# A change to a kernel

A Trainium2 kernel in raw Bass. Each change is traced through the code before it is run; then its result is given, and at the end why.

## The inputs

From the reference program:

~~~python
D_MODEL = 1024
BATCH = 1
SEQ = 1024
DEPTH = 1
SSM_GROUP = 16
SSM_GROUPS = 32
SSM_WIDTH = SSM_GROUP * SSM_GROUPS
SSM_STATE = 64
HEAD_DIM = 64
HEADS_PER_GROUP = 8
ATTN_PATTERNS = ((128, 1), (512, 4), (2048, 16))
N_ATTN_GROUPS = 3
ATTN_WIDTH = HEADS_PER_GROUP * HEAD_DIM
QKV_WIDTH = N_ATTN_GROUPS * ATTN_WIDTH
QBLK = 128
IN_WIDTH = SSM_WIDTH + 3 * QKV_WIDTH + 2 * D_MODEL
SPLIT_POINTS = (SSM_WIDTH, SSM_WIDTH + QKV_WIDTH, SSM_WIDTH + 2 * QKV_WIDTH,
                SSM_WIDTH + 3 * QKV_WIDTH, SSM_WIDTH + 3 * QKV_WIDTH + D_MODEL)
N_EXPERTS = 64
TOP_K = 8
N_EXPERT_GROUPS = 8
TOPK_GROUPS = 4
EXPERT_HIDDEN = 256
SHARED_HIDDEN = 256
ROUTED_SCALE = 2.5
DISPATCH_BLK = 128
LN_EPS = 1e-5
DEEPNORM_ALPHA = (2 * DEPTH) ** 0.25
DEEPNORM_BETA = (8 * DEPTH) ** -0.25
kernel_name = "s5_dilated_attn_gated_moe_deepnorm"
~~~

The reference program's inputs, by name, type and shape:

~~~text
x: float32 [1, 1024, 1024]
w_in: float32 [1, 1024, 7168]
b_in: float32 [1, 7168]
ssm_lam_re: float32 [1, 32, 64]
ssm_lam_im: float32 [1, 32, 64]
ssm_log_dt: float32 [1, 32]
ssm_b_re: float32 [1, 32, 64, 16]
ssm_b_im: float32 [1, 32, 64, 16]
ssm_c_re: float32 [1, 32, 16, 64]
ssm_c_im: float32 [1, 32, 16, 64]
ssm_d: float32 [1, 32, 16]
w_glu: float32 [1, 512, 512]
w_br_ssm: float32 [1, 512, 1024]
w_br_attn: float32 [1, 512, 1024]
w_out: float32 [1, 1024, 1024]
ln1_g: float32 [1, 1024]
ln1_b: float32 [1, 1024]
router_w: float32 [1, 1024, 64]
router_bias: float32 [1, 64]
exp_w_gate: float32 [1, 64, 1024, 256]
exp_w_up: float32 [1, 64, 1024, 256]
exp_w_down: float32 [1, 64, 256, 1024]
sh_w_gate: float32 [1, 1024, 256]
sh_w_up: float32 [1, 1024, 256]
sh_w_down: float32 [1, 256, 1024]
ln2_g: float32 [1, 1024]
ln2_b: float32 [1, 1024]
~~~

## The kernel

This version passes the check below. Parts that the changes do not touch are left out, as marked.

~~~python
from contextlib import ExitStack
import numpy as np
import concourse.bass as bass
from concourse import mybir
F32 = mybir.dt.float32
F32R = mybir.dt.float32r
BF16 = mybir.dt.bfloat16
FP16 = mybir.dt.float16
I32 = mybir.dt.int32
ALU = mybir.AluOpType
ACT = mybir.ActivationFunctionType
AX = mybir.AxisListType
P = 128
D = 1024
L = 1024
KD = D // P
NT = L // P
SSM_W, SSM_C, SSM_G, SSM_N = 512, 16, 32, 64
# ... lines 19 to 22 left out
NG, NH, DH = 3, 8, 64
HP = NH // 2
QKV = NG * NH * DH
IN_W = SSM_W + 3 * QKV + 2 * D
C_Q, C_K, C_V, C_GS, C_GA = SSM_W, SSM_W + QKV, SSM_W + 2 * QKV, SSM_W + 3 * QKV, SSM_W + 3 * QKV + D
NB_COL = IN_W // P
ROW = DH + 2
NE, EH = 64, 256
# ... lines 31 to 39 left out
        self.eng, self.sem, self.base, self.n = eng, sem, 0, 0
# ... lines 41 to 49 left out
        self.before, self.n, self.per_turn = self.base + self.n, 0, per_turn
# ... lines 51 to 54 left out
def mm3(eng, out, lh, ll, rh, rl, first, last):
    eng.matmul(out, lh, rh, start=first, stop=False, skip_group_check=True)
    eng.matmul(out, lh, rl, start=False, stop=False, skip_group_check=True)
    return eng.matmul(out, ll, rh, start=False, stop=last, skip_group_check=True)
# ... lines 59 to 66 left out
    def sb(self, name, shape, dt=F32):
        return self.stack.enter_context(self.nc.sbuf_tensor(name, shape, dt))
    def ps(self, name, shape, dt=F32):
        return self.stack.enter_context(self.nc.psum_tensor(name, shape, dt))
    def sem(self, name):
        self.sems.append(self.nc.alloc_semaphore(name))
        return self.sems[-1]
def constants(nc, m):
# ... lines 75 to 81 left out
    def write(pool):
        ch = Chain(pool, chain_sem)
# ... lines 84 to 87 left out
        ch(pool.iota(odd, pattern=[[-1, P]], base=0, channel_multiplier=1, allow_small_or_imprecise_dtypes=True))
# ... lines 89 to 94 left out
        ch(pool.affine_select(out=ident, in_=ident, compare_op=ALU.not_equal, fill=1.0, base=0,
                              pattern=[[-1, P]], channel_multiplier=1))
        ch(pool.affine_select(out=band, in_=band, compare_op=ALU.is_ge, fill=-NEG, base=0,
                              pattern=[[1, 2 * P]], channel_multiplier=-1))
        ch(pool.affine_select(out=pair, in_=pair, compare_op=ALU.is_ge, fill=-NEG, base=0,
                              pattern=[[-1, P]], channel_multiplier=1))
        ch.sync()
        ch(pool.affine_select(out=band, in_=band, compare_op=ALU.is_ge, fill=-NEG, base=P,
                              pattern=[[-1, 2 * P]], channel_multiplier=1))
        ch.sync()
        pool.sem_inc(c["ready"], 1)
    return c, write
def s5_parameters(pool, sem, t, out):
    ch = Chain(pool, sem)
# ... lines 109 to 161 left out
    pool.sem_inc(t["den_ready"], 1)
# ... lines 163 to 188 left out
def mixer_input(nc, m, cst, io, xT_hi, xT_lo, keep, scr):
    with ExitStack() as stack:
# ... lines 191 to 200 stand in the diff
        lam_rows = a.sb("lam_rows", [PAIRS, 3, P])
        dt_rows = a.sb("dt_rows", [PAIRS, 2])
# ... lines 203 to 224 left out
        d_row = a.sb("d_row", [SSM_C, SSM_G, SSM_C])
        ps_x = a.ps("ps_x", [P, 4, 512])
# ... lines 227 to 237 stand in the diff
        staged, turned, copied_u, copied_w = a.sem("s5_staged"), a.sem("s5_turned"), a.sem("s5_ut"), a.sem("s5_wt")
        k_done, k_copied, v_done, v_copied = a.sem("s5_k"), a.sem("s5_kc"), a.sem("s5_v"), a.sem("s5_vc")
# ... lines 240 to 242 left out
        w_d = io["w_in"][0].rearrange("(q k) n -> q k n", k=KD)
        b_row = io["b_in"]
        TURNS = SSM_G // 4
        ps_ut = ps_u[:, 0].rearrange("p a (b c) -> p (a b) c", b=2)
        ps_wt = ps_u[:, 1].rearrange("p a (b c) -> p a b c", b=2)
        ps_k = ps_u[:, 2].rearrange("p a (b c) -> p (a b) c", b=2)
# ... lines 249 to 258 stand in the diff
            fr, fi = (par[n][:, :].unsqueeze(2).broadcast_to((P, PAIRS, SSM_C)) for n in ("fac_re", "fac_im"))
            pb = [prod[j][:, 0:PAIRS * SSM_C].rearrange("p (a c) -> p a c", c=SSM_C) for j in range(2)]
            for part, op in enumerate((ALU.subtract, ALU.add)):
                ch(dve.tensor_tensor(pb[0], b_raw[:, part, :, :], fr, ALU.mult))
                ch.do(dve.tensor_tensor(pb[1], b_raw[:, 1 - part, :, :], fi, ALU.mult))
                ch.do(dve.tensor_tensor(b_bar[:, part, :, :], pb[0], pb[1], op))
        def s5_outputs(dve, ch, step):
            W4 = (P, PAIRS, T + 1, SSM_C)
            pp = [prod[j][:, 0:PAIRS * (T + 1) * SSM_C].rearrange("p (a t c) -> p a t c", t=T + 1, c=SSM_C) for j in range(2)]
            cc = [c_col[:, j, :, :].unsqueeze(2).broadcast_to(W4) for j in range(2)]
            power = [par[n][:, :, :].unsqueeze(3).broadcast_to(W4) for n in ("pow_re", "pow_im")]
            part, step = divmod(step, 3)
            if step < 2:
                if (part, step) == (0, 0):
                    dve.wait_ge(p_copied, N_PAR)
                ch.do(dve.tensor_tensor(pp[step], cc[step], power[(step + part) % 2], ALU.mult))
            elif part == 0:
                ch.do(dve.tensor_tensor(c_pow[:, 0], pp[0], pp[1], ALU.subtract))
            else:
                ch.do(dve.scalar_tensor_tensor(out=c_pow[:, 1], in0=pp[0], scalar=-1.0, in1=pp[1],
                                               op0=ALU.mult, op1=ALU.subtract))
                dve.sem_inc(cpow_ready, 1)
# ... lines 281 to 295 stand in the diff
                sp.dma_start(scr["k_pad"][:, :, 0:KP0], zeros[:, :].unsqueeze(1).broadcast_to((SSM_C, SSM_G, KP0))).then_inc(stored, 16)
                sp.wait_ge(kd_ready, 1)
# ... lines 298 to 300 left out
            def _(pool):
# ... lines 302 to 308 left out
                pool.sem_inc(par_ready, 1)
# ... lines 310 to 314 left out
            def _(pe):
# ... lines 316 to 337 left out
                pe.wait_ge(ld_par, 16 * (2 + 8 + 1))
# ... lines 339 to 356 stand in the diff
                    for g in range(4):
# ... lines 358 to 379 left out
                    ins.then_inc(v_done, 1)
            @block.scalar
            def _(act):
# ... lines 383 to 386 left out
                for j, n in enumerate(("ssm_b_re", "ssm_b_im")):
                    act.dma_start(b_raw[:, j, :, :], io[n][0].rearrange("(a g) n c -> (g n) a c", g=2)).then_inc(ld_par, 16)
                for j, n in enumerate(("ssm_c_re", "ssm_c_im")):
                    for half in range(2):
                        for g in range(2):
                            act.dma_start(c_rows[:, j, half, SSM_N * g:SSM_N * g + SSM_N],
                                          io[n][0, 16 * half + g:16 * half + 16:2].rearrange("a c n -> a c n")).then_inc(ld_par, 16)
                act.dma_start(d_row[:, :, :], io["ssm_d"].rearrange("o g c -> o (g c)").broadcast_to((SSM_C, SSM_G * SSM_C))
                              .rearrange("p (g c) -> p g c", c=SSM_C)).then_inc(ld_par, 16)
                act.dma_start(bias_u[:, :], b_row[:, 0:SSM_W].broadcast_to((P, SSM_W))).then_inc(ld_bias, 16)
                act.wait_ge(ld_dt, 16)
                act.activation(lam_rows[:, 2, :].rearrange("a (g n) -> a g n", g=2),
                               dt_rows[:, :].unsqueeze(2).broadcast_to((PAIRS, 2, SSM_N)), ACT.Copy).then_inc(dt_ready, 1)
                act.wait_ge(p_turned, 1)
                act.activation(keep["bias_T"][:, :], ps_x[:, 2, 0:NB_COL], ACT.Copy).then_inc(lam_copied, 1)
                for j in range(3):
                    act.activation(lam_raw[:, j, :], ps_x[:, 3, 32 * j:32 * j + PAIRS], ACT.Copy).then_inc(lam_copied, 1)
                for n in range(2 * NT):
                    act.wait_ge(x_turned, n + 1)
# ... lines 406 to 412 stand in the diff
                for j in range(4):
                    act.activation(c_col[:, j // 2, 8 * (j % 2):8 * (j % 2) + 8, :],
                                   ps_x[:, 2, P * j:P * j + P].rearrange("p (a c) -> p a c", c=SSM_C), ACT.Copy).then_inc(p_copied, 1)
                for n in range(WR, 2 * KD):
                    split_hi(act, n)
                with act.Fori(0, TURNS) as it:
                    act.wait_ge(turned, it + 1)
                    act.wait_ge(ut_kept, it)
                    act.wait_ge(v_done, it)
                    act.activation(ut_stage[:, :, :], ps_ut, ACT.Copy).then_inc(copied_u, 1)
                    act.activation(wt_stage[:, :, :, :], ps_wt, ACT.Copy).then_inc(copied_w, 1)
                    act.wait_ge(k_done, it + 1)
                    act.activation(k_resp[:, bass.ds(4 * it, 4), :], ps_k[0:SSM_C, :, :], ACT.Copy).then_inc(k_copied, 1)
            @block.vector
            def _(dve):
# ... lines 428 to 435 stand in the diff
                    dve.tensor_tensor(xT_lo[:, 4 * h:4 * h + 4, s:L:NT], ps_x[:, n % 4, :].rearrange("p (k t) -> p k t", k=4),
                                      xT_hi[:, 4 * h:4 * h + 4, s:L:NT].bitcast(F32), ALU.subtract).then_inc(x_lo_made, 1)
# ... lines 438 to 464 stand in the diff
                        dve.wait_ge(turned, it)
                    for j in range(2):
                        for n, (w, part) in enumerate((("re", 0), ("im", 1), ("re", 1), ("im", 0))):
                            power = par["rpow_" + w][:, bass.ds(2 * it + j, 1), :].rearrange("p o s -> p (o s)")
                            ins = dve.tensor_tensor(w_prod[:, n, j, :].rearrange("p (s c) -> p s c", s=T),
                                                    power.unsqueeze(2).broadcast_to((P, T, SSM_C)),
                                                    b_bar[:, part, bass.ds(2 * it + j, 1), :].broadcast_to((P, T, SSM_C)), ALU.mult)
# ... lines 472 to 487 left out
                def keep_states(it):
                    dve.wait_ge(v_done, it + 1)
# ... lines 490 to 496 left out
                ch.end_loop(TURNS - 1)
                keep_states(TURNS - 1)
                dve.wait_ge(k_copied, TURNS)
                eye = ident[0:SSM_C, 0:SSM_C].unsqueeze(1).broadcast_to((SSM_C, SSM_G, SSM_C))
                ch.do(dve.tensor_tensor(d_row[:, :, :], d_row[:, :, :], eye, ALU.mult))
                dve.tensor_tensor(k_resp[:, :, 0:SSM_C], k_resp[:, :, 0:SSM_C], d_row[:, :, :],
                                  ALU.add).then_inc(kd_ready, 1)
# ... lines 504 to 515 stand in the diff
        qk_hi = [a.sb(n + "_w_hi", [P, KD, P], F32R) for n in "qk"]
        qk_lo = [a.sb(n + "_w_lo", [P, KD, P], F32R) for n in "qk"]
# ... lines 518 to 523 left out
        o_stage = a.sb("o_stage", [P, NBLK, 2 * ROW])
        scan_prod = a.sb("scan_prod", [P, 2, 2 * PAIRS])
# ... lines 526 to 532 stand in the diff
        bias_ready, pads_ready = a.sem("q_bias_ready"), a.sem("k_low_pads")
        proj_done, proj_hi, proj_lo, k_twice = a.sem("proj_done"), a.sem("proj_hi"), a.sem("proj_lo"), a.sem("k_twice")
        s_ready, m_ready, p_ready = a.sem("scores_ready"), a.sem("max_ready"), a.sem("probs_ready")
        t_ready = a.sem("turned_ready")
        tc_even, tc_odd = a.sem("probs_T_even"), a.sem("probs_T_odd")
        o_ready, o_evac = a.sem("o_ready"), a.sem("o_evac")
# ... lines 539 to 541 left out
        w_d = io["w_in"][0].rearrange("(q k) n -> q k n", k=KD)
        b_d = io["b_in"]
# ... lines 544 to 549 left out
        def tokens(rows, g, blk):
            if g == 0:
                return rows[:, P * blk:P * blk + P]
            if g == 1:
                nb, r = divmod(blk, 4)
                at = 512 * nb + r
                return rows[:, at:at + 4 * (P - 1) + 1:4]
            return rows[:, blk:L:8]
        def block_cols(g, blk, before=False):
# ... lines 559 to 570 left out
        def unit(w):
            h, u = divmod(w, NU)
            return h, u // 2, u % 2
# ... lines 574 to 581 stand in the diff
        def sp_load_qk(sp, n):
            if n == 1:
                sp.dma_start(k_first, weights_of(1)).then_inc(ld_k0, 16)
                return
            if n == 2:
                sp.wait_ge(qk_lo_made, 1)
            if n > 2:
                sp.wait_ge(qk_lo_made, n)
            sp.dma_start(qk_raw[:, :, :], weights_of(n)).then_inc(ld_qk, 16)
# ... lines 591 to 601 left out
        def sp_turn(sp, h):
            for half in range(2):
# ... lines 604 to 606 left out
                sp.wait_ge(o_evac, NU * h + 8 * (half + 1))
                sp.wait_ge(p_ready, NU * h + 8 * (half + 1))
# ... lines 609 to 611 left out
        def act_split(act, n):
# ... lines 613 to 621 left out
            act.activation(qk_hi[which][:, :, :], raw_of(n), ACT.Copy, scale=1.0 if which else -LO).then_inc(qk_hi_made, 1)
# ... lines 623 to 631 left out
        def pe_project(pe, step, h):
            quarter, part = divmod(step, 4)
            which, half = divmod(quarter, 2)
            if part == 0:
                if half == 0:
                    pe.wait_ge(qk_lo_made, 2 * h + which + 1)
                if 4 * h + quarter >= 2:
                    pe.wait_ge(proj_lo, 2 * (4 * h + quarter - 1))
            for k in (2 * part, 2 * part + 1):
                ins = mm3(pe, ps_p[:, half, :], qk_hi[which][:, k, :], qk_lo[which][:, k, :],
                          xT_hi[:, k, 512 * half:512 * half + 512], xT_lo[:, k, 512 * half:512 * half + 512],
                          k == 0, k == KD - 1)
            if part == 3:
                ins.then_inc(proj_done, 1)
# ... lines 646 to 648 left out
        def act_high(act, h, which, half):
# ... lines 650 to 653 left out
            if h >= 2:
                act.wait_ge(s_ready, NU * (h - 1))
            for h2 in range(2):
                rows = rows_of(h2)
                act.activation(half_out(two[h2][rows, :], g, half), half_in(ps_p[rows, half, :], g), ACT.Identity,
                               bias=bias_of(which, h, rows)).then_inc(proj_hi, 1)
        def dve_low(dve, h, which, half):
            n, g, par = 4 * h + 2 * which + half, h // HP, h % 2
            for h2 in range(2):
# ... lines 663 to 666 left out
                dve.scalar_tensor_tensor(out=half_out(out, g, half), in0=half_in(ps_p[rows, half, :], g), scalar=bias_of(which, h, rows),
                                         in1=half_out(two[rows, :], g, half).bitcast(F32), op0=ALU.add, op1=ALU.subtract).then_inc(proj_lo, 1)
# ... lines 669 to 673 left out
        def pe_score(pe, w):
            h, blk, h2 = unit(w)
            g, par, before = h // HP, h % 2, has_before(h // HP, blk)
# ... lines 677 to 683 stand in the diff
            pe.matmul(out, q, k_two[par][h2][:, block_cols(g, blk, before)], start=True, stop=False)
# ... lines 685 to 691 stand in the diff
            ins.then_inc(t_ready, 1)
        def pe_values(pe, w):
# ... lines 694 to 699 stand in the diff
            for j, kb in enumerate(blocks):
                ins = pe.matmul(ps_o[:, w % 2, 0:DH], probs_T[:, w % 2, P * j:P * j + P],
# ... lines 702 to 720 stand in the diff
            if w % NU % 8 == 0 and h:
                dve.wait_ge(stored[w % NU // 8], 16 * h)
# ... lines 723 to 727 left out
            dve.tensor_tensor_reduce(out=probs[:, w % 2, 0:n], in0=ps_st[:, w % 2, 0:n], in1=mask, scale=1.0, scalar=-4.0 * NEG,
                                     op0=ALU.add, op1=ALU.min, accum_out=o_stage[:, blk, at:at + 1]).then_inc(m_ready, 1)
        def dve_turned(dve, w):
            n = width(w)
            dve.wait_ge(t_ready, w + 1)
            if w >= 2:
                dve.wait_ge(o_ready, w - 1)
            dve.tensor_copy(probs_T[:, 1, 0:n], ps_st[:, 3, 0:n]).then_inc(tc_odd, 1)
        def dve_values(dve, w):
            h, blk, h2 = unit(w)
            dve.wait_ge(o_ready, w + 1)
            dve.tensor_copy(o_stage[:, blk, ROW * h2:ROW * h2 + DH], ps_o[:, w % 2, 0:DH]).then_inc(o_evac, 1)
        def dve_units(dve, g):
            for w in range(GU * g, GU * (g + 1) + 2):
                h, u = divmod(w, NU)
                own = w < GU * (g + 1)
                if own:
                    dve_max(dve, w)
                if GU * g <= w - 1 < GU * (g + 1) and (w - 1) % 2:
                    dve_turned(dve, w - 1)
# ... lines 748 to 759 stand in the diff
            act.wait_ge(m_ready, w + 1)
            act.activation(probs[:, w % 2, 0:n], probs[:, w % 2, 0:n], ACT.Exp, scale=-1.0,
                           bias=o_stage[:, blk, at + 1:at + 2],
                           accum_out=o_stage[:, blk, at:at + 1]).then_inc(p_ready, 1)
        def act_turned(act, w):
            n = width(w)
            act.wait_ge(t_ready, w + 1)
            if w >= 2:
                act.wait_ge(o_ready, w - 1)
            act.activation(probs_T[:, 0, 0:n], ps_st[:, 2, 0:n], ACT.Copy).then_inc(tc_even, 1)
        def act_units(act, g):
            for w in range(GU * g, GU * (g + 1) + 1):
                h, u = divmod(w, NU)
                own = w < GU * (g + 1)
                if own:
                    act_exp(act, w)
                if w - 1 >= GU * g and (w - 1) % 2 == 0:
                    act_turned(act, w - 1)
# ... lines 778 to 802 stand in the diff
                    sp.wait_ge(stored[half], 16 * TURNS)
            @block.tensor
            def _(pe):
# ... lines 806 to 829 stand in the diff
                for n in range(2):
                    act_split(act, n)
                for half in range(2):
                    act_high(act, 0, 0, half)
                act_split(act, 2)
# ... lines 835 to 848 stand in the diff
                b_q = keep["bias_T"][:, C_Q // P:C_Q // P + TURNS]
                dve.tensor_scalar(b_q, b_q, -LO, 0.0, ALU.mult, ALU.add).then_inc(bias_ready, 1)
# ... lines 851 to 855 left out
                for half in range(2):
                    if half == 0:
# ... lines 858 to 874 stand in the diff
                for j in range(2):
# ... lines 876 to 892 left out
def branch_outputs(nc, m, cst, io, keep, scr, ya_hi, ya_lo, y_tok):
    with ExitStack() as stack:
# ... lines 895 to 914 left out
        TURNS = SSM_G // 4
        with nc.Block() as block:
# ... lines 917 to 935 left out
            def _(pe):
# ... lines 937 to 944 left out
                for it in range(TURNS):
                    if it % (TURNS // 2) == 0:
                        pe.wait_ge(ld_c[2 * it // TURNS], 16 * 2)
                        pe.wait_ge(ld_k[2 * it // TURNS], 16 * T)
# ... lines 949 to 964 left out
            def _(act):
                for s in range(NT + 2):
# ... lines 967 to 979 left out
                    if s >= 2:
                        n = s - 2
                        act.wait_ge(ya_turned, n + 1)
                        act.activation(ya_hi[:, :, n:L:NT], ps_a[:, n % 2, :].rearrange("p (c t) -> p c t", c=4), ACT.Copy).then_inc(ya_hi_made, 1)
# ... lines 984 to 1034 left out
def gated_ssm(nc, m, cst, io, y_tok, y_T, y_hi, y_lo):
    with ExitStack() as stack:
        a = Memory(nc, stack)
        sig = y_tok.rearrange("p s c -> p (s c)").rearrange("p (k t) -> p k t", k=4)
        w_raw = a.sb("glu_raw", [P, 4, SSM_W])
        w_hi, w_lo = a.sb("glu_hi", [P, 4, SSM_W], F32R), a.sb("glu_lo", [P, 4, SSM_W], F32R)
        ps = a.ps("ps_glu", [P, 4, 512])
        ps_z = a.ps("ps_z", [P, 2, 512])
        ld, w_hi_made, w_lo_made = a.sem("ld_glu"), a.sem("glu_hi_made"), a.sem("glu_lo_made")
# ... lines 1044 to 1048 left out
        bank = lambda s: ps[:, s % 4, :].rearrange("p (c t) -> p c t", c=4)
# ... lines 1050 to 1108 left out
def merge(nc, m, cst, io, xT_hi, xT_lo, y2, ya, keep, merged):
    with ExitStack() as stack:
# ... lines 1111 to 1119 left out
        bias = a.sb("m_bias", [P, 2])
# ... lines 1121 to 1132 left out
        half = lambda h: slice(512 * h, 512 * h + 512)
# ... lines 1134 to 1136 left out
        def split_lo(dve, w, n):
            dve.wait_ge(hi_made[w], n)
            dve.tensor_tensor(lo[w][:, :, :], raw[w][:, :, :], hi[w][:, :, :].bitcast(F32), ALU.subtract).then_inc(lo_made[w], 1)
# ... lines 1140 to 1244 left out
        act.activation(self.rows(s), self.rows(s), ACT.Identity, bias=self.agg[:, s, 5:6], scale=self.agg[:, s, 4:5]).then_inc(self.normal, 1)
# ... lines 1246 to 1251 left out
def output_projection(nc, m, cst, io, merged, scr):
    with ExitStack() as stack:
        a = Memory(nc, stack)
        m_hi, m_lo = a.sb("m_hi", [P, KD, L], F32R), a.sb("m_lo", [P, KD, L], F32R)
        w_raw = a.sb("wo_raw", [P, 2, D])
        w_hi, w_lo = a.sb("wo_hi", [P, KD, D], F32R), a.sb("wo_lo", [P, KD, D], F32R)
# ... lines 1258 to 1260 left out
        ld_w, ld_x = [a.sem("ld_wo0"), a.sem("ld_wo1")], a.sem("ld_wox")
# ... lines 1262 to 1265 left out
        w_d = io["w_out"][0].rearrange("(j p) n -> p j n", p=P)
# ... lines 1267 to 1339 left out
def route_and_share(nc, m, cst, io, scr, tab):
    with ExitStack() as stack:
        a = Memory(nc, stack)
        xT_hi, xT_lo = a.sb("x1T_hi", [P, KD, L], F32R), a.sb("x1T_lo", [P, KD, L], F32R)
# ... lines 1344 to 1358 left out
        bias = a.sb("rt_bias", [P, NE])
# ... lines 1360 to 1398 left out
        with nc.Block() as block:
# ... lines 1400 to 1555 left out
            def _(dve):
                ch = Chain(dve, dve_sem)
                tt, ts = dve.tensor_tensor, dve.tensor_scalar
                def split_lo(o, r, hh, n):
                    dve.wait_ge(w_hi_made, n)
                    tt(o[:, :, :], r, hh[:, :, :].bitcast(F32), ALU.subtract).then_inc(w_lo_made, 1)
# ... lines 1562 to 1653 left out
def experts(nc, m, cst, io, scr, tab):
    with ExitStack() as stack:
# ... lines 1656 to 1701 left out
        with nc.Block() as block:
# ... lines 1703 to 1722 left out
            def _(pool):
# ... lines 1724 to 1748 left out
                def turn(n, j, ahead1, ahead2, pair):
# ... lines 1750 to 1772 left out
            def _(pe):
# ... lines 1774 to 1791 left out
                def turn(n, j, ahead1, ahead2, pair):
# ... lines 1793 to 1833 left out
            def _(act):
# ... lines 1835 to 1847 left out
                def turn(n, j, ahead1, ahead2, pair):
# ... lines 1849 to 1891 left out
            def _(dve):
# ... lines 1893 to 1895 left out
                def split_lo(n, w, j, piece):
                    dve.wait_ge(hi_made, 6 * n + 2 * w + piece + 1)
                    cols = slice(1024 * piece, 1024 * piece + 1024)
                    tt(lo[j][w][:, cols], raw[j][w][:, cols], hi[j][w][:, cols].bitcast(F32), ALU.subtract).then_inc(lo_made, 1)
# ... lines 1900 to 1933 left out
                def turn(n, j, ahead1, ahead2):
# ... lines 1935 to 2014 left out
def hybrid_layer(nc, io, scr, out):
    with ExitStack() as stack:
        m = Memory(nc, stack)
        cst, cst["write"] = constants(nc, m)
        with ExitStack() as mixer:
# ... lines 2020 to 2025 left out
            with ExitStack() as branches:
                b = Memory(nc, branches)
                xT_hi, xT_lo = b.sb("xT_hi", [P, KD, L], F32R), b.sb("xT_lo", [P, KD, L], F32R)
# ... lines 2029 to 2043 left out
def kernel(**inputs):
# ... lines 2045 to 2048 left out
    for name, value in inputs.items():
        arr = np.ascontiguousarray(value)
        arrays["in_" + name] = arr
        io[name] = nc.dram_tensor("in_" + name, arr.shape, mybir.dt.from_np(arr.dtype), kind="ExternalInput").ap()
# ... lines 2053 to 2061 left out
~~~

## The check

Each version is built for the chip and then run in the instruction-level simulator with its race detector on. The run must end, and the outputs must be finite and agree with the reference within bounds. A version can fail by a data race, a semaphore race, a deadlock, NaN or inf, wrong values, a read of memory that it has not written, or a refusal by the build. The simulator fills memory that was never written with NaN and refuses most reads of bytes that still belong to an earlier tile.

## Change 1, to the kernel above

~~~diff
--- before.py
+++ after.py
@@ -191,10 +191,10 @@
         a = Memory(nc, stack)
         XR = 2
         x_tok = a.sb("x_tok", [P, XR, D])
-        w_raw = a.sb("u_w_raw", [P, KD, 256])
-        WR = 4
-        w_hi = a.sb("u_w_hi", [P, WR, 256], F32R)
-        w_lo = a.sb("u_w_lo", [P, WR, 256], F32R)
+        RAW, WR = 4, 2
+        w_raw = a.sb("u_w_raw", [P, RAW, SSM_W])
+        w_hi = a.sb("u_w_hi", [P, WR, SSM_W], F32R)
+        w_lo = a.sb("u_w_lo", [P, WR, SSM_W], F32R)
         bias_u = a.sb("bias_u", [P, SSM_W])
         bias_rows = a.sb("bias_rows", [NB_COL, P])
         u_tok = keep["u_tok"]
@@ -227,11 +227,12 @@
         ps_u = a.ps("ps_u", [P, NT // 2, 2, 256])
         ld_x = [a.sem(f"ld_x{j}") for j in range(XR)]
         ld_dt, dt_ready, ld_lam, lam_copied = (a.sem(n) for n in ("ld_dt", "dt_ready", "ld_lam", "lam_copied"))
-        ld_w, ld_par, ld_bias = a.sem("ld_uw"), a.sem("ld_par"), a.sem("ld_bias")
+        ld_w = [a.sem(f"ld_uw{j}") for j in range(RAW)]
+        ld_par, ld_bias = a.sem("ld_par"), a.sem("ld_bias")
         x_turned, x_hi_made, x_lo_made = a.sem("x_turned"), a.sem("x_hi_made"), a.sem("x_lo_made")
         p_turned, p_copied = a.sem("p_turned"), a.sem("p_copied")
         w_hi_made, w_lo_made, w_used = a.sem("uw_hi_made"), a.sem("uw_lo_made"), a.sem("uw_used")
-        u_evac = a.sem("u_evac")
+        u_done, u_evac = a.sem("u_done"), a.sem("u_evac")
         den_ready, rden_ready, par_ready = a.sem("den_ready"), a.sem("rden_ready"), a.sem("par_ready")
         pool_ch, dve_ch = a.sem("mi_pool_ch"), a.sem("mi_dve_ch")
         cpow_ready, zero_ready = a.sem("cpow_ready"), a.sem("zero_ready")
@@ -249,10 +250,13 @@
         ps_v = ps_u[:, 3].rearrange("p a (b c) -> p a b c", b=2)
         N_PAR = 4
         def split_hi(act, n):
-            act.wait_ge(ld_w, 16 * (n // KD + 1))
-            if n >= WR:
-                act.wait_ge(w_used, n - WR + 1)
-            act.activation(w_hi[:, n % WR, :], w_raw[:, n % KD, :], ACT.Copy).then_inc(w_hi_made, 1)
+            act.wait_ge(ld_w[n % RAW], 16 * (n // RAW + 1))
+            half, k = divmod(n - WR, KD)
+            if k == KD - 1 and half >= 0:
+                act.wait_ge(u_done, 4 * (half + 1))
+            elif half >= 0:
+                act.wait_ge(w_used, (KD - 1) * half + k + 1)
+            act.activation(w_hi[:, n % WR, :], w_raw[:, n % RAW, :], ACT.Copy).then_inc(w_hi_made, 1)
         def s5_inputs(dve, ch):
             dve.wait_ge(par_ready, 1)
             dve.wait_ge(ld_par, 16 * (2 + 8 + 1))
@@ -281,15 +285,18 @@
         with nc.Block() as block:
             @block.sync
             def _(sp):
+                def load_w(n):
+                    if n >= RAW:
+                        sp.wait_ge(w_lo_made, n - RAW + 1)
+                    sp.dma_start(w_raw[:, n % RAW, :], w_d[:, n % KD, 0:SSM_W]).then_inc(ld_w[n % RAW], 16)
                 for s in range(NT):
                     if s >= XR:
                         sp.wait_ge(x_turned, 2 * (s - XR + 1))
                     sp.dma_start(x_tok[:, s % XR, :], x_d[:, s, :]).then_inc(ld_x[s % XR], 16)
-                    if s == 0:
-                        sp.dma_start(w_raw[:, :, :], w_d[:, :, 0:256]).then_inc(ld_w, 16)
-                sp.wait_ge(w_hi_made, KD)
-                sp.wait_ge(w_lo_made, KD)
-                sp.dma_start(w_raw[:, :, :], w_d[:, :, 256:512]).then_inc(ld_w, 16)
+                    if s < RAW:
+                        load_w(s)
+                for n in range(RAW, 2 * KD):
+                    load_w(n)
                 sp.wait_ge(cpow_ready, 1)
                 sp.dma_start(scr["c_pow"], c_pow[:, :, :, :, :].rearrange("p a b c d -> p (a b c d)")).then_inc(stored, 16)
                 sp.wait_ge(zero_ready, 1)
@@ -339,18 +346,19 @@
                 for j in range(4):
                     ins = pe.transpose(ps_x[:, 2, P * j:P * j + P], c_rows[:, j // 2, j % 2, :], ident[:, :])
                 ins.then_inc(p_turned, 1)
-                for half in range(2):
-                    if half:
-                        pe.wait_ge(u_evac, NT)
-                    for k in range(KD):
-                        n = half * KD + k
-                        pe.wait_ge(w_hi_made, n + 1)
-                        pe.wait_ge(w_lo_made, n + 1)
-                        for s in range(NT):
-                            ins = mm3(pe, ps_u[:, s // 2, s % 2, :], xT_hi[:, k, s:L:NT], xT_lo[:, k, s:L:NT],
-                                      w_hi[:, n % WR, :], w_lo[:, n % WR, :], k == 0 and s % 2 == 0, k == KD - 1)
-                        ins.then_inc(w_used, 1)
-                pe.wait_ge(u_evac, 2 * NT)
+                for n in range(2 * KD):
+                    half, k = divmod(n, KD)
+                    pe.wait_ge(w_lo_made, n + 1)
+                    for s in range(4 * half, 4 * half + 4):
+                        if half and k == 0:
+                            pe.wait_ge(u_evac, s - 3)
+                        ins = mm3(pe, ps_u[:, s % 4, :, :].rearrange("p a b -> p (a b)"), xT_hi[:, k, s:L:NT], xT_lo[:, k, s:L:NT],
+                                  w_hi[:, n % WR, :], w_lo[:, n % WR, :], k == 0, k == KD - 1)
+                        if k == KD - 1:
+                            ins.then_inc(u_done, 1)
+                        elif s % 4 == 3:
+                            ins.then_inc(w_used, 1)
+                pe.wait_ge(u_evac, NT)
                 pe.wait_ge(cpow_ready, 1)
                 with pe.Fori(0, TURNS) as it:
                     pe.wait_ge(staged, it + 1)
@@ -406,7 +414,7 @@
                     s, h = n // 2, n % 2
                     act.activation(xT_hi[:, 4 * h:4 * h + 4, s:L:NT],
                                    ps_x[:, n % 4, :].rearrange("p (k t) -> p k t", k=4), ACT.Copy).then_inc(x_hi_made, 1)
-                    if n == 1:
+                    if n == 3:
                         for k in range(WR):
                             split_hi(act, k)
                 act.wait_ge(p_turned, 2)
@@ -428,8 +436,12 @@
                 ch = Chain(dve, dve_ch)
                 def split_lo(n):
                     dve.wait_ge(w_hi_made, n + 1)
-                    dve.tensor_tensor(w_lo[:, n % WR, :], w_raw[:, n % KD, :], w_hi[:, n % WR, :].bitcast(F32),
+                    dve.tensor_tensor(w_lo[:, n % WR, :], w_raw[:, n % RAW, :], w_hi[:, n % WR, :].bitcast(F32),
                                       ALU.subtract).then_inc(w_lo_made, 1)
+                def evacuate(s):
+                    dve.wait_ge(u_done, s + 1)
+                    dve.tensor_tensor(u_tok[:, s, :], ps_u[:, s % 4, :, :].rearrange("p a b -> p (a b)"), bias_u[:, :],
+                                      ALU.add).then_inc(u_evac, 1)
                 for n in range(2 * NT):
                     dve.wait_ge(x_hi_made, n + 1)
                     s, h = n // 2, n % 2
@@ -438,27 +450,27 @@
                     if n == 4:
                         for k in range(WR):
                             split_lo(k)
-                for n in range(WR, KD):
+                for n in range(WR, 2 * KD):
+                    if n == KD + 1:
+                        dve.wait_ge(ld_bias, 16)
+                        for s in range(2):
+                            evacuate(s)
                     split_lo(n)
-                    if n == WR:
+                    if n == KD - 3:
                         dve.wait_ge(den_ready, 1)
                         dve.reciprocal(rden[:, :], scratch[:, 11, :]).then_inc(rden_ready, 1)
-                dve.wait_ge(ld_bias, 16)
-                for half in range(2):
-                    dve.wait_ge(w_used, KD * (half + 1))
-                    for s in range(NT):
-                        dve.tensor_tensor(u_tok[:, s, 256 * half:256 * half + 256], ps_u[:, s // 2, s % 2, :],
-                                          bias_u[:, 256 * half:256 * half + 256], ALU.add).then_inc(u_evac, 1)
-                    if half == 0:
-                        for n in range(KD, 2 * KD):
-                            split_lo(n)
-                            if n == KD + 3:
-                                s5_inputs(dve, ch)
-                            if n > KD + 3:
-                                s5_outputs(dve, ch, n - KD - 4)
-                        for step in (4, 5):
-                            s5_outputs(dve, ch, step)
-                dve.wait_ge(u_evac, 2 * NT)
+                    if n == KD + 1:
+                        for s in range(2, 4):
+                            evacuate(s)
+                    if n == KD + 3:
+                        s5_inputs(dve, ch)
+                    if n > KD + 3:
+                        s5_outputs(dve, ch, n - KD - 4)
+                for step in (4, 5):
+                    s5_outputs(dve, ch, step)
+                for s in range(4, NT):
+                    evacuate(s)
+                dve.wait_ge(u_evac, NT)
                 dve.wait_ge(zero_ready, 2)
                 def stage(it, first=False):
                     if not first:
@@ -504,12 +516,12 @@
 def attention(nc, m, cst, io, xT_hi, xT_lo, keep, scr):
     with ExitStack() as stack:
         a = Memory(nc, stack)
-        WR = 3
+        RAW, WR = 3, 2
         NBLK, NU, TURNS = 8, 16, NG * HP
         GU = NU * HP
-        w_raw = a.sb("v_w_raw", [P, KD, 256])
-        w_hi = a.sb("v_w_hi", [P, WR, 256], F32R)
-        w_lo = a.sb("v_w_lo", [P, WR, 256], F32R)
+        w_raw = a.sb("v_w_raw", [P, RAW, 512])
+        w_hi = a.sb("v_w_hi", [P, WR, 512], F32R)
+        w_lo = a.sb("v_w_lo", [P, WR, 512], F32R)
         bias_v = a.sb("bias_v", [P, 512])
         v_cur = keep["u_tok"]
         qk_raw = a.sb("qk_w_raw", [P, KD, P])
@@ -526,7 +538,7 @@
         ps_st = a.ps("ps_st", [P, 4, 512])
         ps_o = a.ps("ps_o", [P, 2, 512])
         ps_p = a.ps("ps_p", [P, 2, 512])
-        ld_vw, ld_bv = a.sem("ld_vw"), a.sem("ld_bv")
+        ld_vw, ld_bv, v_done = [a.sem(f"ld_vw{j}") for j in range(RAW)], a.sem("ld_bv"), a.sem("v_done")
         ld_qk, ld_k0 = a.sem("ld_qkw"), a.sem("ld_k0w")
         vw_hi_made, vw_lo_made, vw_used, v_evac = a.sem("vw_hi_made"), a.sem("vw_lo_made"), a.sem("vw_used"), a.sem("v_evac")
         qk_hi_made, qk_lo_made = a.sem("qkw_hi_made"), a.sem("qkw_lo_made")
@@ -574,8 +586,59 @@
         def width(w):
             h, blk, h2 = unit(w)
             return 256 if has_before(h // HP, blk) else P
-        def sp_load_v(sp, g, half):
-            sp.dma_start(w_raw[:, :, :], w_d[:, :, C_V + 512 * g + 256 * half:C_V + 512 * g + 256 * half + 256]).then_inc(ld_vw, 16)
+        def sp_load_v(sp, n):
+            g, k = n // (2 * KD), n % KD
+            if n >= RAW:
+                sp.wait_ge(vw_lo_made, n - RAW + 1)
+            sp.dma_start(w_raw[:, n % RAW, :], w_d[:, k, C_V + 512 * g:C_V + 512 * g + 512]).then_inc(ld_vw[n % RAW], 16)
+        def sp_load_bias(sp, g):
+            if g:
+                sp.wait_ge(v_evac, NBLK * g)
+            sp.dma_start(bias_v[:, :], b_d[:, C_V + 512 * g:C_V + 512 * g + 512].broadcast_to((P, 512))).then_inc(ld_bv, 16)
+        def act_split_v(act, n):
+            act.wait_ge(ld_vw[n % RAW], 16 * (n // RAW + 1))
+            half, k = divmod(n - WR, KD)
+            if k == KD - 1 and half >= 0:
+                act.wait_ge(v_done, 4 * (half + 1))
+            elif half >= 0:
+                act.wait_ge(vw_used, (KD - 1) * half + k + 1)
+            act.activation(w_hi[:, n % WR, :], w_raw[:, n % RAW, :], ACT.Copy).then_inc(vw_hi_made, 1)
+        def dve_split_v(dve, n):
+            dve.wait_ge(vw_hi_made, n + 1)
+            dve.tensor_tensor(w_lo[:, n % WR, :], w_raw[:, n % RAW, :], w_hi[:, n % WR, :].bitcast(F32),
+                              ALU.subtract).then_inc(vw_lo_made, 1)
+        def dve_evacuate_v(dve, g, blk):
+            dve.wait_ge(v_done, NBLK * g + blk + 1)
+            if blk == 0:
+                dve.wait_ge(ld_bv, 16 * (g + 1))
+                if g:
+                    dve.wait_ge(o_ready, GU * g)
+            dve.tensor_tensor(v_cur[:, blk, :], ps_st[:, blk % 4, :], bias_v[:, :], ALU.add).then_inc(v_evac, 1)
+        def pe_v_step(pe, g, half, k, banks):
+            n = 2 * KD * g + KD * half + k
+            pe.wait_ge(vw_lo_made, n + 1)
+            for bank in banks:
+                blk = 4 * half + bank
+                if k == 0 and half:
+                    pe.wait_ge(v_evac, NBLK * g + bank + 1)
+                if k == 0 and not half and g:
+                    if bank < 2:
+                        pe.wait_ge(m_ready, GU * g - 1 + bank)
+                    else:
+                        pe.wait_ge((tc_even, tc_odd)[bank - 2], GU * g // 2)
+                lhs = [tokens(x[:, k, :], g, blk) for x in (xT_hi, xT_lo)]
+                ins = mm3(pe, ps_st[:, bank, :], lhs[0], lhs[1], w_hi[:, n % WR, :], w_lo[:, n % WR, :], k == 0, k == KD - 1)
+                if k == KD - 1:
+                    ins.then_inc(v_done, 1)
+            if banks[-1] == 3 and k < KD - 1:
+                ins.then_inc(vw_used, 1)
+        def pe_values_weights(pe, g):
+            for k in range(2 if g else 0):
+                pe_v_step(pe, g, 0, k, (2, 3))
+            for k in range(2 if g else 0, KD):
+                pe_v_step(pe, g, 0, k, range(4))
+            for k in range(KD):
+                pe_v_step(pe, g, 1, k, range(4))
         def weights_of(n):
             which, h = n % 2, n // 2
             return w_d[:, :, (C_Q, C_K)[which] + P * h:(C_Q, C_K)[which] + P * h + P]
@@ -677,7 +740,9 @@
             if w % NU == 0:
                 pe.wait_ge(proj_lo, 8 * (h + 1))
                 pe.wait_ge(k_twice, 4 * (h + 1))
-            if w >= 2:
+            if w % GU < 2:
+                pe.wait_ge(v_evac, NBLK * g + 5 + w % GU)
+            elif w >= 2:
                 pe.wait_ge(m_ready, w - 1)
             out = ps_st[:, w % 2, 0:width(w)]
             q = q_two[par][h2][:, block_cols(g, blk)]
@@ -685,7 +750,9 @@
             pe.matmul(out, q, k_low[par][h2][:, block_cols(g, blk, before)], start=False, stop=True).then_inc(s_ready, 1)
         def pe_turn_probs(pe, w):
             pe.wait_ge(p_ready, w + 1)
-            if w >= 2:
+            if w % GU < 2:
+                pe.wait_ge(v_evac, NBLK * (w // GU) + 7 + w % GU)
+            elif w >= 2:
                 pe.wait_ge((tc_even, tc_odd)[w % 2], w // 2)
             for j in range(width(w) // P):
                 ins = pe.transpose(ps_st[:, 2 + w % 2, P * j:P * j + P], probs[:, w % 2, P * j:P * j + P], ident[:, :])
@@ -694,6 +761,8 @@
             h, blk, h2 = unit(w)
             g, hp = divmod(h, HP)
             pe.wait_ge((tc_even, tc_odd)[w % 2], w // 2 + 1)
+            if w % GU == 0:
+                pe.wait_ge(v_evac, NBLK * (g + 1))
             if w >= 2:
                 pe.wait_ge(o_evac, w - 1)
             blocks = [block_before(g, blk), blk] if has_before(g, blk) else [blk]
@@ -702,19 +771,30 @@
                                 v_cur[:, kb, P * hp + DH * h2:P * hp + DH * h2 + DH],
                                 start=(j == 0), stop=(j == len(blocks) - 1))
             ins.then_inc(o_ready, 1)
+        EARLY = 3
+        def projected(h, u):
+            turn, step = (h + 2, u + EARLY - NU) if u + EARLY >= NU else (h + 1, u + EARLY)
+            return (turn, step) if turn < TURNS else None
         def pe_units(pe, g):
-            for w in range(GU * g, GU * (g + 1) + 2):
-                if w < GU * (g + 1):
-                    h, u = divmod(w, NU)
-                    pe_score(pe, w)
-                    if h + 1 < TURNS:
-                        steps = (2 * u, 2 * u + 1) if u < 2 else (u + 2,) if u < 14 else ()
-                        for step in steps:
-                            pe_project(pe, step, h + 1)
-                if GU * g <= w - 1 < GU * (g + 1):
+            last = GU * (g + 1)
+            for w in range(GU * g, last):
+                h, u = divmod(w, NU)
+                pe_score(pe, w)
+                if projected(h, u):
+                    turn, step = projected(h, u)
+                    pe_project(pe, step, turn)
+                if w - 1 >= GU * g:
                     pe_turn_probs(pe, w - 1)
                 if w - 2 >= GU * g:
                     pe_values(pe, w - 2)
+            more = g + 1 < NG
+            if more:
+                pe_v_step(pe, g + 1, 0, 0, (0, 1))
+            pe_turn_probs(pe, last - 1)
+            pe_values(pe, last - 2)
+            if more:
+                pe_v_step(pe, g + 1, 0, 1, (0, 1))
+            pe_values(pe, last - 1)
         def dve_max(dve, w):
             h, blk, h2 = unit(w)
             g, n = h // HP, width(w)
@@ -748,12 +828,14 @@
                 if w - 2 >= GU * g:
                     dve_values(dve, w - 2)
                 if own and h + 1 < TURNS:
-                    if u in (3, 7, 11, 15):
+                    if u in (2, 6, 10, 14):
                         dve_low(dve, h + 1, u // 8, u // 4 % 2)
                     if u == 1:
                         dve_split(dve, 2 * h + 3)
                     if u == 9 and h + 2 < TURNS:
                         dve_split(dve, 2 * h + 4)
+                if own and h % HP == HP - 1 and h + 1 < TURNS and u in (5, 8):
+                    dve_split_v(dve, 2 * KD * (g + 1) + u // 8)
         def act_exp(act, w):
             h, blk, h2 = unit(w)
             n, at = width(w), ROW * h2 + DH
@@ -778,25 +860,30 @@
                 if own and h + 1 < TURNS:
                     if u == 0:
                         act_split(act, 2 * h + 3)
-                    if u in (2, 6, 10, 14):
+                    if u in (1, 5, 9, 13):
                         act_high(act, h + 1, u // 8, u // 4 % 2)
                     if u == 8 and h + 2 < TURNS:
                         act_split(act, 2 * h + 4)
+                if own and h % HP == HP - 1 and h + 1 < TURNS and u in (4, 7):
+                    act_split_v(act, 2 * KD * (g + 1) + u // 7)
         with nc.Block() as block:
             @block.sync
             def _(sp):
                 for n in range(2):
                     sp_load_qk(sp, n)
-                sp_load_v(sp, 0, 0)
-                for n in (2, 3):
-                    sp_load_qk(sp, n)
+                sp_load_bias(sp, 0)
+                for n in range(RAW):
+                    sp_load_v(sp, n)
+                sp_load_qk(sp, 2)
                 for g in range(NG):
-                    sp.wait_ge(vw_lo_made, 2 * KD * g + KD)
-                    sp_load_v(sp, g, 1)
-                    sp.wait_ge(v_evac, 8 * g + 4)
+                    for n in range(2 * KD * g + RAW, 2 * KD * (g + 1)):
+                        sp_load_v(sp, n)
+                        if n == RAW:
+                            sp_load_qk(sp, 3)
                     if g + 1 < NG:
-                        sp.wait_ge(vw_lo_made, 2 * KD * (g + 1))
-                        sp_load_v(sp, g + 1, 0)
+                        sp_load_bias(sp, g + 1)
+                        for n in range(2 * KD * (g + 1), 2 * KD * (g + 1) + RAW):
+                            sp_load_v(sp, n)
                     for h in range(HP * g, HP * (g + 1)):
                         sp_turn(sp, h)
                 for half in range(2):
@@ -806,24 +893,10 @@
                 for step in range(16):
                     pe_project(pe, step, 0)
                 for g in range(NG):
-                    for half in range(2):
-                        if g and not half:
-                            pe.wait_ge(v_evac, 8 * g)
-                            pe.wait_ge(m_ready, GU * g)
-                            pe.wait_ge(o_evac, GU * g)
-                            pe.wait_ge(tc_odd, GU * g // 2)
-                            pe.wait_ge(tc_even, GU * g // 2)
-                        for k in range(KD):
-                            n = 2 * KD * g + KD * half + k
-                            pe.wait_ge(vw_lo_made, n + 1)
-                            for blk in range(NBLK):
-                                if half and k == 0 and blk % 2 == 0:
-                                    pe.wait_ge(v_evac, 8 * g + blk // 2 + 1)
-                                lhs = [tokens(x[:, k, :], g, blk) for x in (xT_hi, xT_lo)]
-                                ins = mm3(pe, ps_st[:, blk // 2, 256 * (blk % 2):256 * (blk % 2) + 256], lhs[0], lhs[1],
-                                          w_hi[:, n % WR, :], w_lo[:, n % WR, :], k == 0 and blk % 2 == 0, k == KD - 1)
-                            ins.then_inc(vw_used, 1)
-                    pe.wait_ge(v_evac, 8 * (g + 1))
+                    pe_values_weights(pe, g)
+                    if g == 0:
+                        for step in range(EARLY):
+                            pe_project(pe, step, 1)
                     pe_units(pe, g)
             @block.scalar
             def _(act):
@@ -835,14 +908,8 @@
                 for half in range(2):
                     act_high(act, 0, 1, half)
                 for g in range(NG):
-                    if g:
-                        act.wait_ge(v_evac, 8 * g)
-                    act.dma_start(bias_v[:, :], b_d[:, C_V + 512 * g:C_V + 512 * g + 512].broadcast_to((P, 512))).then_inc(ld_bv, 16)
-                    for n in range(2 * KD * g, 2 * KD * (g + 1)):
-                        act.wait_ge(ld_vw, 16 * (n // KD + 1))
-                        if n >= WR:
-                            act.wait_ge(vw_used, n - WR + 1)
-                        act.activation(w_hi[:, n % WR, :], w_raw[:, n % KD, :], ACT.Copy).then_inc(vw_hi_made, 1)
+                    for n in range(2 * KD * g + (WR if g else 0), 2 * KD * (g + 1)):
+                        act_split_v(act, n)
                     act_units(act, g)
             @block.vector
             def _(dve):
@@ -858,17 +925,18 @@
                         dve.wait_ge(pads_ready, 4)
                     dve_low(dve, 0, 1, half)
                 for g in range(NG):
-                    for half in range(2):
-                        for n in range(2 * KD * g + KD * half, 2 * KD * g + KD * half + KD):
-                            dve.wait_ge(vw_hi_made, n + 1)
-                            dve.tensor_tensor(w_lo[:, n % WR, :], w_raw[:, n % KD, :], w_hi[:, n % WR, :].bitcast(F32),
-                                              ALU.subtract).then_inc(vw_lo_made, 1)
-                        dve.wait_ge(vw_used, 2 * KD * g + KD * (half + 1))
-                        dve.wait_ge(ld_bv, 16 * (g + 1))
-                        bias = bias_v[:, 256 * half:256 * half + 256].unsqueeze(1).broadcast_to((P, 2, 256))
-                        for j in range(4):
-                            dve.tensor_tensor(v_cur[:, 2 * j:2 * j + 2, 256 * half:256 * half + 256],
-                                              ps_st[:, j, :].rearrange("p (b c) -> p b c", b=2), bias, ALU.add).then_inc(v_evac, 1)
+                    first = 2 * KD * g
+                    for n in range(first + (WR if g else 0), first + KD + 1):
+                        dve_split_v(dve, n)
+                    for blk in range(2):
+                        dve_evacuate_v(dve, g, blk)
+                    dve_split_v(dve, first + KD + 1)
+                    for blk in range(2, 4):
+                        dve_evacuate_v(dve, g, blk)
+                    for n in range(first + KD + 2, first + 2 * KD):
+                        dve_split_v(dve, n)
+                    for blk in range(4, NBLK):
+                        dve_evacuate_v(dve, g, blk)
                     dve_units(dve, g)
             @block.gpsimd
             def _(pool):
~~~

### Trace

1. Hunks in order.
- `mixer_input` buffers: `w_raw` [P,4,512], `w_hi`/`w_lo` [P,2,512].
- Semaphores: `ld_w[0..3]`, `u_done`.
- `split_hi`: slots `n%4`, `n%2`; waits on `u_done`/`w_used`.
- SP `load_w(n)`, n = 0..15, slice k = `n%8` of `w_d`.
- PE U projection: four tokens tiles per half, one `ps_u` bank each, 512 columns.
- ACT first splits move to x step 3.
- DVE `split_lo`, new `evacuate(s)`, reordered loop, final wait `u_evac` 8.
- `attention` buffers: `w_raw` [P,3,512], `w_hi`/`w_lo` [P,2,512]; `ld_vw[0..2]`, `v_done`.
- New V helpers on `ps_st` banks 0..3, `v_cur`, `bias_v`.
- `pe_score`, `pe_turn_probs`, `pe_values`: `v_evac` waits.
- `pe_units`: projection steps shifted by 3; early V steps.
- `dve_low` at u = 2,6,10,14; `act_high` at 1,5,9,13; early V splits.
- SP, PE, ACT, DVE top loops rewritten.

2. Space and legality. Mixer: 8+4+4 KiB before and after. Attention: 8+3+3 before, 6+4+4 after. Each new matmul writes 512 fp32 columns; the Trainium skill, PSUM — Partial Sum Buffer, allows one 2 KiB bank per matmul and one PSUM tensor input per VectorE instruction, and both evacuations have exactly one. Each bank now holds one group, opened with `k == 0`.

3. Mixer counts. PE adds `w_used` once for n = 0..6 and 8..14, `u_done` four times at n = 7 and 15. Can `split_hi(n)` overwrite slot `n%2` early? n=0,1: `divmod` gives half −1, no wait. n=2: `w_used` 1 (PE n=0). n=9: (0,7), `u_done` 4 (PE n=7). n=10: (1,0), `w_used` 8 (PE n=8). n=15: (1,5), 13 (PE n=13). The Trainium skill, TensorE: Matmul & The Clock Gate, states that matmuls complete in program order, so the increment on the last one covers the step. `split_lo(n)` follows through `w_hi_made`. `load_w(n)` waits `w_lo_made` n−3, that is `split_lo(n-4)`, which itself followed the ACT read; one DMA per `ld_w` slot is in flight. The dropped PE wait on `w_hi_made` is implied by `w_lo_made`.

4. Mixer banks and cycles. PE n=8 reopens bank `s%4` behind `u_evac` s−3 = 1..4. DVE order: `split_lo(8)`, evacuate 0,1, `split_lo(9)` (needs `u_done` 4, from PE n=7, which needs only `w_lo_made` 8), evacuate 2,3, `split_lo(10)` (needs PE n=8, needing `u_evac` 4, already issued). No cycle. `ld_bias` is awaited before the first evacuation. `u_evac` ends at 8, which PE and DVE both await before `ps_ut` and `u_tok` are reused. The PE wait for `xT_lo` lies in lines left out.

5. V counts. `vw_used` gains 7 per half, `v_done` 4 per half. `act_split_v(16)`: `divmod(14,8)` = (1,6), `vw_used` 14, PE n=14. n=17: (1,7), `v_done` 8. n=18: (2,0), `vw_used` 15, given only when `banks[-1] == 3`, the (2,3) call for n=16, issued after its (0,1) call. n=19: 16. n=47: (5,5), 41? Recount: 7·5+5+1 = 41; PE n=45 is half 5, k=5, giving 35+6 = 41, matching. Loads run 0–2, 3–15, 16–18, 19–31, 32–34, 35–47, each once, so `16*(n//3+1)` on `ld_vw[n%3]` is right. `u // 7` at u=4,7 and `u // 8` at u=5,8 give 0,1; the top loops then start at first+2.

6. Removed group-start waits. GU = 64. The early step on bank 0 waits `m_ready` 63 (`dve_max(62)` reads bank 0), bank 1 waits 64 (`dve_max(63)`). Banks 2 and 3 wait `tc_even` 32 (`act_turned(62)`) and `tc_odd` 32 (`dve_turned(63)`). The dropped `o_evac` wait guarded `ps_o`, which V does not touch; `pe_values(64)` keeps `o_evac` 63. `pe_turn_probs(63)` writes bank 3 and `pe_values` writes `ps_o` while V groups are open in banks 0,1 only, so no written-bits are cleared under them. Half 1 reopens a bank behind `v_evac` 8g+bank+1.

7. After V. `pe_score` at w%64 = 0,1 waits `v_evac` 8g+5, 8g+6: blocks 4,5, banks 0,1. `pe_turn_probs` waits 8g+7, 8g+8: blocks 6,7, banks 2,3. `pe_values(64g)` waits 8(g+1), all of `v_cur`. Could `v_cur` be overwritten under the previous group's reads? `dve.wait_ge(o_ready, GU * g)` at block 0 prevents it. `bias_v` for g+1 is loaded behind `v_evac` 8(g+1) and read behind `ld_bv` 16(g+1).

8. Projection timing. In turn h, u = 0..12 runs steps 3..15 of h+1, u = 13..15 steps 0..2 of h+2; turn 1's steps 0..2 are issued before `pe_units(0)`; h=10, u≥13 yields none. Quarters end at u = 0,4,8,12; `act_high` at 1,5,9,13 maps to (0,0),(0,1),(1,0),(1,1), `dve_low` one unit later likewise. Step 8 at u=5 needs `qk_lo_made` 2h+4 (`dve_split(2h+3)`, u=1) and the low of quarter 0 (u=2). Step 12 at u=9 needs the low from u=6. Step 0 at u=13 needs `qk_lo_made` 2h+5 (u=9) and `proj_lo` 2(4h+7), quarter 2's low at u=10, which follows `dve_values(8)`, issued by PE at u=10. Every producer sits at an earlier unit. `act_high` still waits `s_ready` 16h. The waits inside `act_split`, `dve_low` and the Pool stream are left out.

9. Boundary cycles. PE after `pe_score(63)`: early step needs `vw_lo_made` 17 (DVE u=5) and `m_ready` 64; `dve_max(63)` comes after `dve_values(60)`, whose PE part is issued. The second early step needs 18 (DVE u=8). Loads 16–18 are issued before `sp_turn(0)`, behind `v_evac` 8 and `vw_lo_made` ≤16, which need no unit. Load 19 follows `sp_turn(3)`, which needs `o_evac` 64; `pe_values(63)` needs no load past 17. At the start, `sp_load_qk(2)` precedes the V loop and `sp_load_qk(3)` waits `qk_lo_made` 3, reached by a split that no printed V wait holds back. DVE's order 8, evac 0,1, 9, evac 2,3, 10 repeats step 4.

10. Weighing. No printed access lacks its wait, all counts agree, and no cycle appears. The riskiest new access is the early V matmul into `ps_st` banks 0,1 while group g's last units are in flight, closed by `pe.wait_ge(m_ready, GU * g - 1 + bank)`. The remaining risk lies in left-out waits tuned to the old timing. The version is expected to pass.

Verdict before the run: it passes the check (chance of passing: 85 in 100).

### Result

The version passed the check. It also gave the right result on a Trainium2 chip.

## Why change 1 passed

A near version failed with a semaphore race:

~~~text
SemaphoreRace: Activation (I-944) waits for semaphore $121 uw_used >= 7, which can be met by PE (I-666) (incremented it to 7) and also by PE (I-680) (incremented it to 8): on hardware the wait may pass after either.
~~~

From that version to this one:

~~~diff
--- before.py
+++ after.py
@@ -252,6 +252,9 @@
         def split_hi(act, n):
             act.wait_ge(ld_w[n % RAW], 16 * (n // RAW + 1))
-            if n >= WR:
-                act.wait_ge(w_used, n - WR + 1)
+            half, k = divmod(n - WR, KD)
+            if k == KD - 1 and half >= 0:
+                act.wait_ge(u_done, 4 * (half + 1))
+            elif half >= 0:
+                act.wait_ge(w_used, (KD - 1) * half + k + 1)
             act.activation(w_hi[:, n % WR, :], w_raw[:, n % RAW, :], ACT.Copy).then_inc(w_hi_made, 1)
         def s5_inputs(dve, ch):
@@ -356,6 +359,4 @@
                         elif s % 4 == 3:
                             ins.then_inc(w_used, 1)
-                    if k == KD - 1:
-                        pe.sem_inc(w_used, 1)
                 pe.wait_ge(u_evac, NT)
                 pe.wait_ge(cpow_ready, 1)
@@ -597,6 +598,9 @@
         def act_split_v(act, n):
             act.wait_ge(ld_vw[n % RAW], 16 * (n // RAW + 1))
-            if n >= WR:
-                act.wait_ge(vw_used, n - WR + 1)
+            half, k = divmod(n - WR, KD)
+            if k == KD - 1 and half >= 0:
+                act.wait_ge(v_done, 4 * (half + 1))
+            elif half >= 0:
+                act.wait_ge(vw_used, (KD - 1) * half + k + 1)
             act.activation(w_hi[:, n % WR, :], w_raw[:, n % RAW, :], ACT.Copy).then_inc(vw_hi_made, 1)
         def dve_split_v(dve, n):
@@ -627,9 +631,6 @@
                 if k == KD - 1:
                     ins.then_inc(v_done, 1)
-            if banks[-1] == 3:
-                if k == KD - 1:
-                    pe.sem_inc(vw_used, 1)
-                else:
-                    ins.then_inc(vw_used, 1)
+            if banks[-1] == 3 and k < KD - 1:
+                ins.then_inc(vw_used, 1)
         def pe_values_weights(pe, g):
             for k in range(2 if g else 0):
~~~

The weak point is the reuse of slot `n % WR` in `w_hi`/`w_lo` at `k == KD - 1`, where the step's last matmul carries `u_done` instead of `w_used`.

The near version supplied the missing count with a separate `pe.sem_inc(w_used, 1)`. The Trainium skill, PSUM — Partial Sum Buffer, states the deciding rule: semaphore ops run on the sequencer, which waits only for dispatch, so a bare `sem_inc` does not signal that earlier matmuls are complete, while an increment attached to the matmul does. There `split_hi(8)` waited for 8 − 2 + 1 = 7. By the counts in the message, I-666 (the seventh increment) is the last matmul of n = 6 and I-680 (the eighth) is the `sem_inc` of n = 7. The gap of 14 fits: one wait, 12 matmuls, the increment. Firing early, it supplies the seventh count, and ACT could overwrite slot 0 while n = 6 still reads it (no chip run of the near version is shown). Message and skill page agree.

In this version every printed increment of `w_used` and `u_done` hangs on a matmul, and matmuls complete in order. `split_hi(8)` waits `w_used` 7, given by n = 6 alone. `split_hi(9)` takes `act.wait_ge(u_done, 4 * (half + 1))`, which is 4, the last matmul of n = 7. `act_split_v` does the same with `v_done`; the near version's `pe.sem_inc(vw_used, 1)` had the same form, though the message does not name it.

The trace in hindsight. The forecast was right. Steps 3 and 5 decided it: they matched a sample of the `w_used`/`u_done` and `vw_used`/`v_done` waits each to one matmul increment (9 → `u_done` 4, 15 → 13, 47 → 41), and step 3 cited in-order completion. One step held a false count: step 7 says that `bias_v` for g+1 is read behind `ld_bv` 16(g+1), but `dve.wait_ge(ld_bv, 16 * (g + 1))`, called for group g+1, waits for 16(g+2). That is the count after the g+2 loads up to that group, so the code is right and the verdict did not turn on the slip. Step 10 ranked the early V matmul as riskiest, whereas the near version broke at the slot counter. Three steps rested on left-out lines: step 4 (PE wait for `xT_lo`), step 8 (waits in `act_split`, `dve_low`, Pool) and step 9 (the split giving `qk_lo_made` 3). The simulator showed no race or deadlock there; the separate chip run gave the right result.

To carry over. When a matmul's increment moves to another semaphore on some loop steps, check that each wait value on the old counter is recounted and that every increment it does not count is ordered after the wait or after the increments it counts; a separate `sem_inc` on TensorE can fire before earlier matmuls finish.
